# A change to a kernel

A Trainium2 kernel in raw Bass. Each change is traced through the code before it is run; then its result is given, and at the end why.

## The inputs

From the reference program:

~~~python
D_MODEL = 1024
BATCH = 1
SEQ = 256
DEPTH = 2
MLA_HEADS = 4
MLA_NOPE = 128
MLA_ROPE = 64
MLA_V = 128
MLA_Q_RANK = 384
MLA_KV_RANK = 256
ROPE_THETA = 10000.0
DIFF_HEADS = 4
DIFF_QK = 64
DIFF_V = 2 * DIFF_QK
MIX_WIDTH = MLA_HEADS * MLA_V + DIFF_HEADS * DIFF_V
IN_SIZES = (MLA_Q_RANK, MLA_KV_RANK, MLA_ROPE,
            DIFF_HEADS * 2 * DIFF_QK, DIFF_HEADS * 2 * DIFF_QK, DIFF_HEADS * DIFF_V)
IN_COLS = MLA_Q_RANK + MLA_KV_RANK + MLA_ROPE + 3 * DIFF_HEADS * 2 * DIFF_QK
NUM_BUCKETS = 32
MAX_DISTANCE = 128
D_FF_DENSE = 2816
N_EXPERTS = 8
TOP_K = 2
D_FF_EXPERT = 3584
N_DENSE = (DEPTH + 1) // 2
N_MOE = DEPTH // 2
DN_ALPHA = (2 * DEPTH) ** 0.25
DN_BETA = (8 * DEPTH) ** -0.25
BLOCK_Q = 128
PLE_DIM = 256
N_EVEN = (DEPTH + 1) // 2
N_ODD = DEPTH // 2
RG_WIDTH = 512
RG_BLOCKS = 8
RG_BLOCK = RG_WIDTH // RG_BLOCKS
RG_CONV = 4
RG_C = 8.0
ML_HEADS = 4
ML_HEAD_DIM = 128
ML_WIDTH = ML_HEADS * ML_HEAD_DIM
ML_CONV = 4
ML_CHUNK = 64
AT_HEADS = 16
def setup_inputs(seed=0):
    out = dict(first_inputs(seed))
    for name, value in second_inputs(seed + 1).items():
        if name != "x":
            out[name + "_2"] = value
    return out
def setup_inputs(seed=0):
    import zlib
    import numpy as np
    out = dict(_drawn_inputs(seed))
    spreads = {}
    factors = {'mla_q_norm': 8.0,
     'mla_kv_norm': 8.0,
     'diff_lambda': 2.745,
     'diff_norm': 6.262,
     'norm_ple_2': 5.795,
     'rg_b_a_2': 8.0,
     'rg_b_x_2': 8.0,
     'ml_conv_b_2': 7.6,
     'at_q_norm_2': 8.0,
     'at_k_norm_2': 8.0,
     'at_sinks_2': 52.279,
     'ff_conv_b_2': 4.494}
    for name, (base, spread) in spreads.items():
        noise = np.random.default_rng([zlib.crc32(name.encode()), seed]).standard_normal(out[name].shape)
        drawn = base * np.exp(spread * noise) if base else spread * noise
        out[name] = __import__('jax').numpy.asarray(drawn.astype(out[name].dtype))
    for name, factor in factors.items():
        out[name] = (out[name] * factor).astype(out[name].dtype)
    return out
~~~

## The kernel

This version passes the check below. Parts that the changes do not touch are left out, as marked.

~~~python
import math
from contextlib import ExitStack
import numpy as np
import concourse.bass as bass
from concourse import mybir
ALU = mybir.AluOpType
ACT = mybir.ActivationFunctionType
F = mybir.dt.float32
I32 = mybir.dt.int32
FR = mybir.dt.float32r
AX = mybir.AxisListType.X
MUL, ADD, SUB, MAX, MIN = ALU.mult, ALU.add, ALU.subtract, ALU.max, ALU.min
P = 128
CAP = 128
NP = 256 // CAP
NS = 3
NX = 4
NU = 6
# ... lines 19 to 25 left out
SMALLS = [("qn0", 3), ("qn1", 3), ("kvn0", 2), ("kvn1", 2), ("dn0", 1), ("dn1", 1),
# ... lines 27 to 31 left out
def offsets(table):
    at, out = 0, {}
# ... lines 34 to 37 left out
def const_array():
# ... lines 39 to 67 left out
    cs, sn = np.cos(ang).T, np.sin(ang).T
# ... lines 69 to 88 left out
    def tick(self, *names):
        self.n += self.step
        self.name(*names)
        return self.sem, self.step
    def name(self, *names):
        if self.draft:
            self.known.update((x, self.n) for x in names)
    def of(self, name):
        return self.sem, (self.known.get(name, self.step) if self.draft else self.known[name])
    def last(self):
        return self.sem, self.n
class Stream:
    def __init__(self):
        self.loads, self.units, self.un, self.ld = [], [], {}, {}
        self.pos, self.held = 0, {}
    def add(self, name, src, shape, by="cols", ring=NS):
# ... lines 105 to 110 left out
        self.un[name] = [len(self.units), len(self.units) + 1]
# ... lines 112 to 186 left out
    dd = {name: draft.dram_tensor(f"d_{name}", x.shape, x.dtype, kind="Internal").ap() for name, x in d.items()}
# ... lines 188 to 193 left out
        self.w_hi, self.w_lo = sig(f"w_hi{tag}"), sig(f"w_lo{tag}")
        self.landed = [sig(f"w_landed{tag}{i}", 16) for i in range(slots)]
        self.w = w
        self.hi_at = self.lo_at = self.dma_at = 0
def program(nc, ctx, d, out, known, draft):
    T, V, A, G, Y = nc.tensor, nc.vector, nc.scalar, nc.gpsimd, nc.sync
    def sb(name, shape, dt=F):
        return ctx.enter_context(nc.sbuf_tensor(name, shape, dt))
    def sig(name, step=1):
        return Sig(ctx.enter_context(nc.semaphore(name)), step, known.setdefault(name, {}), draft)
    coff, cn = offsets(CONSTS)
    soff, sn = offsets(SMALLS)
    CT = sb("consts", [P, cn])
    SM = sb("smalls", [P, sn])
    X = sb("X", [P, 2, 1024])
    XT = sb("XT", [P, 8, 256])
    LG = sb("LG", [P, 2, 1024])
# ... lines 211 to 213 left out
    XH = sb("xh", [P, 8, 256], FR)
    XL = sb("xl", [P, 8, 256], FR)
# ... lines 216 to 219 left out
    SC = sb("SC", [P, 1024])
    AR = sb("arena", [P, AREA])
    POS = sb("pos", [P, 256], I32)
    BV = sb("bv", [P, 512])
    FL = sb("flag", [P, 8], I32)
# ... lines 225 to 230 stand in the diff
    YHf = YH[:, 0:4, :].rearrange("p a b -> p (a b)")
    YLf = YL[:, 0:4, :].rearrange("p a b -> p (a b)")
    main = Side(sig, "", all_loads(d), NS + NX)
    more = Side(sig, "_again", again_loads(d), NS + NX)
    pe, act, dve, pool = main.pe, main.act, main.dve, main.pool
    un = main.w.un
    x_in = [sig(f"xT_landed{c}", 16) for c in range(4)]
    smalls_in, consts_in, pos_in = sig("smalls_landed", 16), sig("consts_landed", 16), sig("pos_landed", 16)
    ln0_in = sig("ln0_landed", 16)
# ... lines 240 to 245 stand in the diff
        return CT[:, o:o + n]
    def S(name):
        o, n = soff[name]
        return SM[:, o:o + n]
    ident, ones = C("ident"), C("ones")[:, 0:128]
    def ar(o, *shape):
        n = int(np.prod(shape))
        assert o + n <= AREA
        w = AR[:, o:o + n]
        if len(shape) == 2:
            return w.rearrange("p (a b) -> p a b", a=shape[0])
        return w
    def flat(x):
        return x.rearrange("p a b -> p (a b)")
    def heads(x, h):
        return x.rearrange("p (h x) -> p h x", h=h)
    emptied = {b: [] for b in range(8)}
    def bk(b):
        return PSM[:, b, :]
    def pair(i):
        return PSM[:, 2 * i:2 * i + 2, :].rearrange("p a b -> p (a b)")
# ... lines 267 to 272 left out
    def take(b):
        claim_bank(b)
        return bk(b)
    def claim(i):
        claim_bank(2 * i + 1, claim_bank(2 * i))
        return pair(i)
    def empties(b, *by):
        emptied[b] = list(by)
    def drained(i, *by):
        empties(2 * i, *by)
        empties(2 * i + 1, *by)
    def hold_clock(b, n, first=None, second=None):
        ps, w, x = take(b), ones if first is None else first, C("ones") if second is None else second
        for _ in range(n):
            i = T.matmul(ps[:, 0:256], w, x, start=True, stop=True)
        name = ("held", b, pe.n)
        i.then_inc(*pe.tick(name))
        empties(b, (pe, name))
# ... lines 291 to 301 left out
    def unit(s, n):
# ... lines 303 to 306 left out
    def load_to(s, m):
        while s.dma_at < m:
            i = s.dma_at
            src, _, by, q, before, u0 = s.w.loads[i]
            if before is not None:
                Y.wait_ge(*s.w_lo.of(s.w.loads[before][5] + 1))
            elif s is main and q >= NS:
                Y.wait_ge(*pe.of(("m1.T1", "m1.dav1", "m1.aT0", "m1.aav1")[q - NS]))
            Y.dma_start(raw_view(s, i), src).then_inc(*s.landed[q].tick(i))
            s.dma_at += 1
    def hi_to(s, n, end=None):
        while s.hi_at < min(n, len(s.w.units) if end is None else end):
            i = s.hi_at
            m, h = s.w.units[i]
            if h == 0:
                A.wait_ge(*s.landed[s.w.loads[m][3]].of(m))
            if i >= NU:
                A.wait_ge(*s.pe.of(("unit", i - NU)))
            A.activation(unit(s, i)[0], raw_half(s, i), ACT.Copy).then_inc(*s.w_hi.tick(i))
            s.hi_at += 1
    def lo_to(s, n, end=None):
        while s.lo_at < min(n, len(s.w.units) if end is None else end):
            i = s.lo_at
            hi, lo = unit(s, i)
            V.wait_ge(*s.w_hi.of(i))
            V.tensor_tensor(lo, raw_half(s, i), hi.bitcast(F), SUB).then_inc(*s.w_lo.tick(i))
            s.lo_at += 1
    def gemm_a(ps, s, n, c0, x, kn, xw=None):
# ... lines 335 to 345 left out
        T.matmul(ps, x[0], w[0], start=first, stop=False)
        T.matmul(ps, x[0], w[1], start=False, stop=False)
        return T.matmul(ps, x[1], w[0], start=False, stop=last)
    def by_chunks(st):
        return lambda k: [dve.of(f"{st}.x{k // 2}")] if k % 2 == 0 else []
    def by_blocks(st):
        return lambda k: [dve.of(f"{st}.x{t}{k // 4}") for t in range(2)] if k % 4 == 0 else []
# ... lines 353 to 361 left out
        ps = claim(ab[t])
# ... lines 363 to 383 left out
    def act_keep1(st, ab, scale, bias):
        def high(c):
            A.activation(XH[:, 2 * c:2 * c + 2, P:256], XT[:, 2 * c:2 * c + 2, P:256], ACT.Copy).then_inc(*act.tick(f"{st}.h1{c}"))
# ... lines 387 to 424 left out
        ps, hd = claim(i), 2 if two else 1
# ... lines 426 to 433 left out
    def dve_scales(name, i, w, inv_n, eps, at=256):
        ps = pair(i)
# ... lines 436 to 448 left out
    def scales_at(w, at=256):
        return SC[:, at + 2 * w:at + 4 * w].rearrange("p (t n) -> p t n", t=2)
    def spread(ps, r, n, hd):
        m = P // hd
        for t in range(2):
            for h in range(hd):
                i = T.matmul(ps[h * m:(h + 1) * m, t * P:(t + 1) * P],
                             r[:, t, hd * n + h:hd * n + h + 1].to_broadcast([P, m]), ident, start=True, stop=True)
        return i
    def dve_soft(st, u, L, bias_ap, scale, ps, W, sink=None):
# ... lines 459 to 467 left out
        V.tensor_reduce(nm, L, AX, MAX, negate=True).then_inc(*dve.tick(f"{st}.m{u}"))
# ... lines 469 to 517 left out
        A.activation(half(Z, t, 1), half(Z, t, 1), ACT.Identity, scale=y, bias=nb).then_inc(*act.tick(f"{st}.z{t}1"))
# ... lines 519 to 531 left out
    def act_square(st, Z, t, h, ready):
        _, _, _, _, _, _, ss, _ = norm_tiles(t)
        for s, name in ready(t, h):
            A.wait_ge(*s.of(name))
        A.activation(half(Z, t, h), half(X, t, h), ACT.Square, scale=1.0 / 32, accum_out=ss[:, h:h + 1]
                     ).then_inc(*act.tick(f"{st}.sq{t}"))
    def pe_vector(name, i):
        ps = claim(i)
        for k in range(8):
            x = T.matmul(ps[:, k * P:(k + 1) * P], S(name)[:, k:k + 1].to_broadcast([P, P]), ident, start=True, stop=True)
        x.then_inc(*pe.tick(f"{name}.v"))
        drained(i, (act, f"{name}.v"))
    def act_vector(name, i, dst):
        A.wait_ge(*pe.of(f"{name}.v"))
        A.activation(dst, pair(i), ACT.Copy).then_inc(*act.tick(f"{name}.v"))
    def dve_gain(st, Z, t, b, rows):
        V.tensor_tensor(half(Z, t, b), half(X, t, b), rows[:, b * 512:(b + 1) * 512], MUL).then_inc(*dve.tick(f"{st}.z{t}{b}"))
    def pe_rows(st, Z, banks, t, between=None):
# ... lines 550 to 569 left out
        A.activation(junk, half(X, t, b), ACT.Square, scale=1.0 / 32, accum_out=ss[:, b:b + 1]).then_inc(*act.tick(f"{st}.ms"))
# ... lines 571 to 707 left out
    def pe_mixer(l):
        st = f"m{l}"
        U = un[f"{st}.in3"][0]
        def proj(n, b, xw=None):
            ps = take(b)
            for c in range(2):
                chunk(n, c, ps, xw if c == 0 else None)
        def chunk(n, c, ps, xw=None):
# ... lines 716 to 807 left out
        ps = take(1)
# ... lines 809 to 840 left out
        second = up(3, 1)
# ... lines 842 to 847 left out
        ps = claim(0)
# ... lines 849 to 862 left out
        ps, w = claim(2), unit(main, uv)
# ... lines 864 to 922 left out
    def act_mixer(l):
# ... lines 924 to 932 left out
        def latent(n, b):
            A.wait_ge(*pe.of(f"{st}.in{n}"))
            cs = (2 * n, 2 * n + 1) if n < 2 else (4,)
# ... lines 936 to 1170 left out
        G.dma_start(CC, bass.AP(tensor=base.tensor, offset=base.offset, ap=[[1, P], [384, 4], [1, 256]])
                    ).then_inc(*tz_in.tick("tz"))
    def pe_ffn(st, nj, xw, gu, yp, tail, turn, between={}):
# ... lines 1174 to 1204 left out
        last = [(j, c) for j in range(nj - tail, nj) for c in range(2)]
# ... lines 1206 to 1319 left out
    HBA, HBX, HMN, HBO, DIF = SC[:, 992:996], SC[:, 996:1000], SC[:, 1000:1004], SC[:, 1004:1008], SC[0:4, 1008:1016]
# ... lines 1321 to 1325 left out
    def dve_log1p(dst, e, s, q, steps=()):
# ... lines 1327 to 1401 left out
    YE = [x.rearrange("p a b -> p (a b)")[:, 1024:2048] for x in XX]
# ... lines 1403 to 1405 left out
    YB, TB, MB = [PSM[:, 4 + h, :] for h in range(2)], PSM[:, 6, :], PSM[:, 7, :]
    RL, RPOS, RMSK, RGATE, RRANK, RS2 = (SC[:, 512 + 16 * n:528 + 16 * n] for n in range(6))
    PIX, GEFF = SC[:, 1016:1017], SC[:, 908:912]
    XS, YS, G0 = flat(XT[:, 0:4, :]), flat(XT[:, 4:8, :]), ar(4608, 1024)
# ... lines 1410 to 1412 left out
        ps = claim(2)
# ... lines 1414 to 1423 left out
        ps = claim(2)
# ... lines 1425 to 1428 left out
        ps = claim(0)
# ... lines 1430 to 1442 left out
        ps = pair(2)
# ... lines 1444 to 1492 left out
    def dve_places():
        def each(x):
            return x.rearrange("p (r t e) -> p r t e", r=2, t=2)
        kept, at, both, row = EQ[:, 0:16], EQ[:, 16:32], EQ[:, 32:64], EQ[:, 64:96]
# ... lines 1497 to 1499 left out
        V.scalar_tensor_tensor(at.rearrange(te, t=2), C("iota")[:, 0:8].unsqueeze(1).to_broadcast([P, 2, 8]), 128.0,
                               RPOS.rearrange(te, t=2), MUL, ADD).then_inc(*dve.tick())
# ... lines 1502 to 1553 left out
    def by_matrix(s, e):
        return s is more or e == 7
    def pe_experts(s):
# ... lines 1557 to 1605 left out
        def product(e, j, m):
            for n in range(2):
                if (j, m) == (0, 0):
                    T.wait_ge(*s.dve.of(f"xe{e}.{n}"))
                for c, u in enumerate(s.w.un[f"{'gu'[m]}{e}.{j}.{n}"]):
# ... lines 1611 to 1615 left out
                    i.then_inc(*s.pe.tick(("unit", u), f"{'gu'[m]}{e}.{j}"))
        def down(e, j, ns=range(2)):
            T.wait_ge(*s.dve.of(f"hl{e}.{j}"))
            if j == 0 and e > 0:
                T.wait_ge(*(s.dve if by_matrix(s, e - 1) else s.act).of(f"y{e - 1}.1"))
            for n in ns:
                for c, u in enumerate(s.w.un[f"d{e}.{j}.{n}"]):
                    w, o = unit(s, u), (2 * n + c) * P
                    T.wait_ge(*s.w_lo.of(u))
# ... lines 1625 to 1627 left out
                    i.then_inc(*s.pe.tick(("unit", u), f"down{e}.{j}"))
        def down_last():
            T.wait_ge(*s.dve.of("hl7.6"))
            units = [u for n in range(2) for u in s.w.un[f"d7.6.{n}"]]
            for h in range(2):
                for c, u in enumerate(units):
                    w = unit(s, u)
                    if h == 0:
                        T.wait_ge(*s.w_lo.of(u))
# ... lines 1637 to 1678 left out
        for i in range(4):
            drained(i, (s.dve, "end"))
    def act_experts(s):
        end = s.w.moe_end[1]
        def prepared(e):
            A.wait_ge(*s.pe.of(f"st{e}"))
            A.activation(ST[e % 2], MB[:, 0:256], ACT.Copy).then_inc(*s.act.tick())
            A.activation(GC8[:, e:e + 1], MB[:, 256:257], ACT.Copy).then_inc(*s.act.tick(f"st{e}"))
        def gathered(e, b):
            A.wait_ge(*s.pe.of(f"xe{e}.{b}"))
            A.activation(XE[0][:, 4 * b:4 * b + 4, :], gather_bank(e, b).rearrange("p (k c) -> p k c", k=4), ACT.Copy
                         ).then_inc(*s.act.tick(f"xe{e}.{b}"))
        def turned(e, j):
            A.wait_ge(*s.pe.of(f"ht{e}.{j}"))
            A.activation(HH[(e + j) % 2][0], TB, ACT.Copy).then_inc(*s.act.tick(f"hh{e}.{j}"))
# ... lines 1694 to 1699 stand in the diff
            for j in range(7):
                hi_to(s, s.w.un[f"g{e}.{j}.1"][1] + NU, end)
                silu(e, j)
                if (e, j) == (0, 0) and by_matrix(s, 0):
# ... lines 1704 to 1717 left out
            hi_to(s, s.w.un[f"d{e}.5.1"][1] + NU, end)
            if e < 7:
                gathered(e + 1, 1)
            hi_to(s, s.w.un[f"d{e}.6.1"][1] + NU, end)
            if e < 7:
# ... lines 1723 to 1733 stand in the diff
            if s is main and e:
                V.wait_ge(*pe.of("xe0.1"))
# ... lines 1736 to 1742 left out
        def gathered(e, b):
            V.wait_ge(*s.act.of(f"xe{e}.{b}"))
            V.tensor_tensor(XE[1][:, 4 * b:4 * b + 4, :], gather_bank(e, b).rearrange("p (k c) -> p k c", k=4),
                            XE[0][:, 4 * b:4 * b + 4, :].bitcast(F), SUB).then_inc(*s.dve.tick(f"xe{e}.{b}"))
        def turned(e, j):
            V.wait_ge(*s.act.of(f"hh{e}.{j}"))
            V.tensor_tensor(HH[(e + j) % 2][1], TB, HH[(e + j) % 2][0].bitcast(F), SUB).then_inc(*s.dve.tick(f"hl{e}.{j}"))
# ... lines 1750 to 1815 left out
        def last():
            given(7)
            for n in (0, 2, 1, 3):
                scattered(7, n)
            s.dve.name("end")
        return last
    second = {}
    def read_flag(eng):
# ... lines 1824 to 1880 stand in the diff
            for h in range(2):
# ... lines 1882 to 1887 left out
        V.tensor_scalar(v, var, 1e-5, None, ADD).then_inc(*dve.tick())
# ... lines 1889 to 1919 stand in the diff
    HL, HP = [ar(12288, 4, 128), QK[:, 0:4, :]], [ar(13312, 4, 128), QK[:, 4:8, :]]
    R = [ar(12800 + 256 * n, 256)[0:4, :] for n in range(4)]
    IFS, IFE, IFL, IFQ, IFW = (ar(13824 + 16 * n, 2, 8)[:, :, 0:(4 if n else 8)] for n in range(5))
    GC, EM = SC[:, 540:556], SC[:, 556:572]
    DN, ND, DD = SC[:, 576:584], SC[:, 584:592], SC[:, 592:600]
    def pe_hybrid():
        def proj(i, name, between=(), xw=None):
            ps = claim(i)
            for c, u in enumerate(un[f"hy.{name}0"] + un[f"hy.{name}1"]):
                x = gemm_a(ps[:, c * 256:(c + 1) * 256], main, u, 0, XX, 8, xw if c == 0 else None)
# ... lines 1930 to 1936 stand in the diff
            T.wait_ge(*act.of("nm0.k"))
# ... lines 1938 to 1945 stand in the diff
            ps = claim(1)
            T.wait_ge(*dve.of("hy.lf"))
            for t in range(2):
                T.transpose(ps[0:4, t * P:(t + 1) * P], IFS[:, t, 0:4], ident)
                x = T.transpose(ps[0:4, 256 + t * P:256 + (t + 1) * P], IFL[:, t, :], ident)
            x.then_inc(*pe.tick("hy.rows"))
            drained(1, (dve, "hy.ri"))
        def rows_turned():
# ... lines 1954 to 1959 left out
            drained(1, (dve, "hy.gc"))
        def spread_rows():
            for t, i in ((0, 1), (1, 0)):
# ... lines 1963 to 1966 left out
                drained(i, (dve, f"hy.b{t}"))
        def logits():
            for t, i in ((0, 0), (1, 2)):
# ... lines 1970 to 1974 left out
                drained(i, (dve, f"hy.l{t}"))
        def gates():
            for i, name in ((3, "rwa"), (0, "rwx")):
# ... lines 1978 to 1983 left out
                drained(i, (act, f"hy.{name}"))
        def turn(t, i):
# ... lines 1986 to 1991 left out
            drained(i, *([(dve, "hy.p1"), (act, "hy.p1")] if t else [(act, "hy.p0")]))
# ... lines 1993 to 2008 left out
        def norm():
            T.wait_ge(*dve.of("hy.ss.r"))
            ps = claim(2)
            for h in range(4):
# ... lines 2013 to 2019 stand in the diff
        gate_rows()
        proj(2, "k", (None, None, rows_turned, spread_rows))
        proj(3, "gr")
        ps = claim(1)
        for n in range(2):
            for h, u in enumerate(un[f"hy.v{n}"]):
                w = unit(main, u)
                T.wait_ge(*main.w_lo.of(u))
# ... lines 2028 to 2031 left out
                x.then_inc(*pe.tick(("unit", u), "hy.v"))
                if (n, h) == (0, 0):
                    logits()
        drained(1, (dve, "hy.v"))
# ... lines 2036 to 2039 left out
        pe_project("hy", (1, 3), lambda kk: YY if kk < 4 else XX, halves("hyo"), {2: norm},
                   lambda t: pe_rows("nf0", ar(0, 2, 1024), NF, t), early=True)
        drained(1, (dve, "nf0.a01"))
        drained(3, (dve, "nf0.a11"))
# ... lines 2044 to 2057 stand in the diff
                                 ).then_inc(*act.tick(f"hy.{name}t{p}"))
        def conv_tanh(name, o, p):
            s = slice(o + 2 * p, o + 2 * p + 2)
            A.wait_ge(*dve.of(f"hy.{name}c{p}"))
            A.activation(QK[:, s, :], QC[:, s, :], ACT.Tanh, scale=0.5).then_inc(*act.tick(f"hy.{name}s{p}"))
        def weigh_exp(t):
            W = P * (t + 1)
            A.wait_ge(*dve.of(f"hy.b{t}"))
            for h in range(4):
# ... lines 2067 to 2079 stand in the diff
                A.activation(dst[:, c, :], pair(i)[:, c * 256:(c + 1) * 256], ACT.Tanh, scale=0.5, bias=hb[:, c:c + 1]
                             ).then_inc(*act.tick(f"hy.{name}"))
        A.wait_ge(*act.last())
        for f, dst in ((ACT.Exp, AA), (ACT.Tanh, TR)):
            for c in range(4):
                A.activation(dst[:, c, :], TR[:, c, :], f, scale=NSP[:, c:c + 1], bias=NSP[:, c:c + 1]
                             ).then_inc(*act.tick("hy.ta"))
        conv_tanh("q", 0, 0)
        hi_to(main, u0 + 10)
        A.wait_ge(*dve.of("hy.xi"))
# ... lines 2090 to 2096 stand in the diff
        weigh_exp(1)
        conv_tanh("k", 4, 0)
        hi_to(main, u0 + 14)
        conv_tanh("k", 4, 1)
# ... lines 2101 to 2107 stand in the diff
        A.wait_ge(*dve.of("hy.gin"))
        A.activation(flat(GZ), flat(GZ), ACT.Tanh, scale=GELU_C).then_inc(*act.tick("hy.gt"))
        hi_to(main, u0 + 20)
        for c in range(2):
            A.wait_ge(*dve.of("hy.rg"))
            A.activation(YH[:, 2 * c:2 * c + 2, :], MT[:, 2 * c:2 * c + 2, :], ACT.Copy).then_inc(*act.tick(f"hyo.xh{c}"))
        A.wait_ge(*pe.of("hy.T0"))
        A.activation(HP[0], heads(pair(3)[:, 0:512], 4), ACT.Copy).then_inc(*act.tick("hy.p0"))
        A.wait_ge(*pe.of("hy.T1"))
        A.activation(HP[1][:, 2:4, :], heads(pair(2), 4)[:, 2:4, :], ACT.Copy).then_inc(*act.tick("hy.p1"))
        for t in range(2):
            A.wait_ge(*pe.of(f"hy.av{t}"))
            A.activation(MT[:, 4:8, t * P:(t + 1) * P], heads(pair(3)[:, t * 512:(t + 1) * 512], 4), ACT.Copy
                         ).then_inc(*act.tick(f"hy.mt{t}"))
        hi_to(main, u0 + 22)
# ... lines 2123 to 2131 stand in the diff
            A.activation(OO[:, c, :], OO[:, c, :], ACT.Identity, scale=HMN[:, c:c + 1], bias=HMN[:, c:c + 1]
                         ).then_inc(*act.tick("hy.og"))
        hi_to(main, u0 + 24)
        hi_to(main, u0 + 26)
# ... lines 2136 to 2139 left out
    def dve_hybrid():
        u0 = un["hy.xr0"][0] + NU
        mw, rw = S("mcw").rearrange("p (j c) -> p j c", j=4), S("rcw").rearrange("p (j c) -> p j c", j=4)
        def taps(dst, src, w, c, name):
            for s in range(1, 4):
                if s > 1:
# ... lines 2146 to 2151 stand in the diff
                taps(QC[:, c, :], QK[:, c, :], mw, c, f"hy.{name}c{p}")
        def conv_silu(name, o, p):
            s = slice(o + 2 * p, o + 2 * p + 2)
            V.wait_ge(*act.of(f"hy.{name}s{p}"))
            V.scalar_tensor_tensor(QC[:, s, :], QK[:, s, :], 1.0, QC[:, s, :], ADD, MUL).then_inc(*dve.tick(f"hy.{name}"))
        def weigh_in(t):
# ... lines 2158 to 2161 left out
            V.tensor_tensor(HL[t][:, :, 0:W], heads(pair(1 - t)[:, 0:4 * W], 4),
                            C("maskM")[:, 256 - W:256].unsqueeze(1).to_broadcast([P, 4, W]), ADD).then_inc(*dve.tick(f"hy.b{t}"))
# ... lines 2164 to 2170 left out
        def divisors():
# ... lines 2172 to 2180 left out
            V.tensor_tensor(d2, d2, EM.rearrange("p (t n) -> p t n", t=2)[:, :, 4:8], MAX).then_inc(*dve.tick())
            V.wait_ge(*dve.last())
# ... lines 2183 to 2194 stand in the diff
        taps(XC[:, 1, :], XR[:, 1, :], rw, 1, "hy.xc")
        V.wait_ge(*act.of("hy.ife"))
# ... lines 2197 to 2199 left out
        taps(XC[:, 2, :], XR[:, 2, :], rw, 2, "hy.xc")
        taps(XC[:, 3, :], XR[:, 3, :], rw, 3, "hy.xc")
        lo_to(main, u0 + 6)
# ... lines 2203 to 2209 stand in the diff
        V.wait_ge(*dve.last())
        V.tensor_tensor(R[0], pair(1)[0:4, 0:256], R[1], SUB).then_inc(*dve.tick("hy.ri"))
        V.wait_ge(*dve.last())
        V.tensor_tensor_scan(R[2], C("ones")[0:4, :], R[0], -3.0e38, MUL, MAX).then_inc(*dve.tick())
        V.wait_ge(*dve.last())
        V.tensor_tensor(R[3], R[1], R[2], ADD).then_inc(*dve.tick("hy.row3"))
        conv_taps("q", 0, 1)
        conv_silu("q", 0, 0)
# ... lines 2218 to 2229 stand in the diff
        conv_taps("k", 4, 1)
        conv_silu("k", 4, 0)
        lo_to(main, u0 + 14)
        conv_silu("k", 4, 1)
        V.wait_ge(*act.of("hy.sqrt"))
        V.scalar_tensor_tensor(TI, TI, 0.5, TR, MUL, MUL).then_inc(*dve.tick())
# ... lines 2236 to 2242 stand in the diff
        weigh(1)
        V.wait_ge(*act.of("hy.gt"))
        V.scalar_tensor_tensor(GR, GZ, 1.0, GR, ADD, MUL).then_inc(*dve.tick("hy.gelu"))
        lo_to(main, u0 + 18)
        V.wait_ge(*pe.of("hy.if"))
        V.wait_ge(*dve.of("hy.gelu"))
        V.scalar_tensor_tensor(MT[:, 0:4, :], GR, 0.5, XR, MUL, MUL).then_inc(*dve.tick("hy.rg"))
# ... lines 2250 to 2257 stand in the diff
        for c in range(2):
            V.wait_ge(*act.of(f"hyo.xh{c}"))
# ... lines 2260 to 2265 stand in the diff
        V.tensor_tensor(OO, OO, MT[:, 4:8, :], MUL).then_inc(*dve.tick("hy.om2"))
        lo_to(main, u0 + 24)
        lo_to(main, u0 + 26)
        V.wait_ge(*dve.of("hy.om2"))
        V.wait_ge(*pe.of("hy.sp"))
        V.tensor_tensor(MT[:, 4:8, :], OO, heads(pair(2), 4), MUL).then_inc(*dve.tick("hy.mrg"))
# ... lines 2272 to 2275 left out
    WE = [ar(6656 + o, 4, 128 * n) for o, n in ((0, 1), (1024, 2), (512, 1), (2048, 2))]
# ... lines 2277 to 2288 left out
    def pe_values(t):
        if t == 0:
            take(1)
        for h, u in enumerate(un["wi.v"]):
            T.wait_ge(*dve.of(f"nm1.x{t}{h}"))
            T.wait_ge(*main.w_lo.of(u))
# ... lines 2295 to 2297 left out
            if t:
                x.then_inc(*pe.tick(("unit", u), "wi.v"))
        empties(1, (act, "wi.v"))
    def pe_window():
        def qk(n, c, xw=None):
# ... lines 2303 to 2307 left out
            x.then_inc(*pe.tick(("unit", u), f"wi.qk{n}{c // 2}"))
# ... lines 2309 to 2317 left out
        def rope(n):
            for i, b in enumerate(RO_BANKS[n]):
                take(b)
                T.wait_ge(*dve.of(f"wi.g{n}{i}"))
                T.matmul(bk(b), C("rot"), flat(QB[:, 2 * i:2 * i + 2, :]), start=True, stop=True).then_inc(*pe.tick(f"wi.ro{n}"))
                empties(b, (dve, f"wi.ro{n}"))
        def spread_keys():
# ... lines 2325 to 2330 left out
            drained(2, (dve, "wi.k"))
# ... lines 2332 to 2426 left out
    def act_window():
# ... lines 2428 to 2433 left out
        def soft(u):
            nm, sm, sk, _ = soft_cols(u)
            gr, t = u // 2, u % 2
            L = WE[u % 4]
# ... lines 2438 to 2495 left out
    def dve_window():
# ... lines 2497 to 2538 left out
        def maxima(u):
            nm, _, sk, x = soft_cols(u)
            gr, t, L = u // 2, u % 2, WE[u % 4]
# ... lines 2542 to 2636 left out
        st, Z = f"p{l}", ar(8192, 2, 1024)
# ... lines 2638 to 2672 left out
    def dve_ple_rows(l):
        name, o0, Z = f"np{l}", un[f"p{l}.o0"][0], ar(8192, 2, 1024)
        for t in range(2):
            for b in range(2):
                V.wait_ge(*pe.of(f"c{l}.y{t}{b}"))
                V.tensor_tensor(half(X, t, b), half(X, t, b), bank(FFN_Y[l])(t, b), ADD).then_inc(*dve.tick(f"{name}.a{t}{b}"))
# ... lines 2679 to 2688 left out
    def act_ple(l, t, h):
# ... lines 2690 to 2692 left out
        A.activation(half(TG, t, h), res(PLE_O[l], t, h), ACT.Tanh, scale=NH[:, t:t + 1]).then_inc(*act.tick(f"{st}.t{t}{h}"))
    def dve_ple(l, t, h):
# ... lines 2695 to 2700 left out
        V.scalar_tensor_tensor(half(X, t, h), half(TG, t, h), 0.5, half(X, t, h), MUL, ADD
                               ).then_inc(*dve.tick(f"{st}.X{t}{h}"))
    NF, NPB = [(0, 1), (4, 5)], [(2, 3), (6, 7)]
    GAIN = {"nf0": LG[:, 0, :], "np0": LG[:, 1, :], "nf1": flat(XT[:, 0:4, :]), "np1": flat(XT[:, 4:8, :])}
# ... lines 2705 to 2707 left out
    def of(sem, st):
        return lambda t, h: [(sem, f"{st}{t}{h}")]
    def tensor_program():
# ... lines 2711 to 2716 left out
        for t in range(2):
            drained(F0_Y[t], (dve, f"f0ln.a{t}1"))
# ... lines 2719 to 2724 left out
        for i in range(4):
            drained(i, (dve, "end"))
# ... lines 2727 to 2730 left out
        for t in range(2):
            drained(FFN_Y[0][t], (dve, f"np0.a{t}1"))
# ... lines 2733 to 2737 left out
        for t in range(2):
            drained(FFN_Y[1][t], (dve, f"np1.a{t}1"))
        pe_ple(1, None)
    def scalar_program():
        hi_to(main, 1)
        for c in range(4):
            A.wait_ge(*x_in[c].of("all"))
            act_x("m0i", c)
        act_mixer(0)
        act_ffn("f0", 11, 2, act_swiglu)
# ... lines 2748 to 2755 stand in the diff
            st, o2 = f"c{l}", un[f"p{l}.o2"][0] + NU
            act_rows_norm(f"nf{l}", NF, [ar(8192 + 512 * n, 512) for n in range(4)],
                          lambda: hi_to(main, un[f"{st}.g0"][0] + 4))
            act_vector(("nf1", "np1")[l], 0, GAIN[("nf1", "np1")[l]])
# ... lines 2760 to 2779 left out
    def vector_program():
# ... lines 2781 to 2791 left out
        dve_hybrid()
        for l in range(2):
# ... lines 2794 to 2799 stand in the diff
            dve_ple_rows(l)
            dve_rows_scale(f"np{l}", NV, NR, NW1, NW2)
# ... lines 2802 to 2804 left out
            if l == 0:
                Z = ar(2048, 2, 1024)
# ... lines 2807 to 2817 left out
                lo_to(main, un["wi.qk2a"][1] + 1)
                dve_window()
# ... lines 2820 to 2829 stand in the diff
        load_to(main, 1)
        for c in range(4):
            Y.dma_start(XT[:, 2 * c:2 * c + 2, :], d["xT"][256 * c:256 * c + 256, :].rearrange("(k p) n -> p k n", p=P)
                        ).then_inc(*x_in[c].tick("all"))
        Y.dma_start(SM[:, :], d["smalls"]).then_inc(*smalls_in.tick("all"))
        load_to(main, 2)
        Y.dma_start(CT[:, :], d["consts"]).then_inc(*consts_in.tick("all"))
        load_to(main, 5)
        Y.dma_start(X[:, :, :], d["x"].rearrange("(t p) n -> p t n", p=P)).then_inc(*res_in.tick("all"))
        load_to(main, 7)
        Y.dma_start(LG[:, 0, :], d["ln1_g0"].partition_broadcast(P)).then_inc(*ln0_in.tick())
        load_to(main, 8)
        Y.dma_start(LG[:, 1, :], d["ln1_b0"].partition_broadcast(P)).then_inc(*ln0_in.tick(("ln", 0)))
        load_to(main, 9)
        Y.dma_start(POS[:, :], d["positions"].partition_broadcast(P)).then_inc(*pos_in.tick("all"))
        Y.dma_start(BV[:, :], d["b_v"].partition_broadcast(P)).then_inc(*b_v_in.tick("all"))
# ... lines 2846 to 2850 left out
        for t in range(2):
            for h in range(2):
                Y.wait_ge(*dve.of(f"p1.X{t}{h}"))
                Y.dma_start(out[t * P:(t + 1) * P, h * 512:(h + 1) * 512], half(X, t, h)).then_inc(*out_done.tick("all"))
        Y.wait_ge(*out_done.of("all"))
# ... lines 2856 to 2956 left out
~~~

## The check

Each version is built for the chip and then run in the instruction-level simulator with its race detector on. The run must end, and the outputs must be finite and agree with the reference within bounds. A version can fail by a data race, a semaphore race, a deadlock, NaN or inf, wrong values, a read of memory that it has not written, or a refusal by the build. The simulator fills memory that was never written with NaN and refuses most reads of bytes that still belong to an earlier tile. The race detector takes semaphore waits and drains, with what follows from them, as order. Queue order serves between TensorE's matmuls and transposes, except in the row-tile case below; on another engine it does not order a compute instruction's write after an earlier compute instruction's read, whatever the distance. It also counts as data races, when nothing orders them, two engines on one PSUM bank and 32-partition quadrant, reads included; two matmuls from different row tiles of one tiling mode into one bank and quadrant; and two Pool instructions in which different Q7 cores both read or both write the same 16 partitions, the cores being counted from each operand's start partition. A wait on an engine's compute instruction covers its earlier compute instructions. Most reads of SBUF or PSUM bytes last written under another tensor's name are refused, padding included.

## Change 1, to the kernel above

~~~diff
--- before.py
+++ after.py
@@ -225,6 +225,7 @@
     IDX = sb("idx", [P, 8], I32)
     XD = nc.dram_tensor("token_rows", (1536, 1024), F, kind="Internal").ap()
     YD = nc.dram_tensor("expert_rows", (896, 1024), F, kind="Internal").ap()
+    VD = nc.dram_tensor("gain_rows", (2, 1024), F, kind="Internal").ap()
     PSM = ctx.enter_context(nc.psum_tensor("psum", [P, 8, 512], F))
     XX, YY, CK = (XH, XL), (YH, YL), (YH[:, 3:5, :], YL[:, 3:5, :])
     MT = XT
@@ -240,6 +241,7 @@
     b_v_in = sig("bv_landed", 16)
     filled, sent, rows_in, rows_out = (sig(f"{x}_landed", 16) for x in ("fill", "sent", "rows_in", "rows_out"))
     back_in = [sig(f"back{n}_landed", 16) for n in range(4)]
+    gain_rows = sig("gain_rows_landed", 16)
     res_in, ln_in, tz_in, out_done = sig("x_landed", 16), sig("ln_landed", 16), sig("tz_landed", 16), sig("out_landed", 16)
     def C(name):
         o, n = coff[name]
@@ -1694,6 +1696,12 @@
         def silu(e, j):
             A.wait_ge(*s.pe.of(f"g{e}.{j}"))
             A.activation(TH[(e + j) % 2], GU[(e + j) % 2][0], ACT.Silu).then_inc(*s.act.tick(f"g{e}.{j}"))
+        def ys(e):
+            for h in range(2):
+                y = YE[0] if by_matrix(s, e) else YS
+                if e == 7:
+                    A.wait_ge(*s.pe.of(f"down7.6.{h}"))
+                A.activation(y[:, h * 512:(h + 1) * 512], YB[h], ACT.Copy).then_inc(*s.act.tick(f"y{e}.{h}"))
         gathered(0, 0)
         gathered(0, 1)
         for e in range(8):
@@ -1723,11 +1731,9 @@
                 A.wait_ge(*s.pe.of(f"down{e}.6"))
             if not by_matrix(s, e) and e > 0:
                 A.wait_ge(*rows_out.of(e - 1))
-            for h in range(2):
-                y = YE[0] if by_matrix(s, e) else YS
-                if e == 7:
-                    A.wait_ge(*s.pe.of(f"down7.6.{h}"))
-                A.activation(y[:, h * 512:(h + 1) * 512], YB[h], ACT.Copy).then_inc(*s.act.tick(f"y{e}.{h}"))
+            if e < 7:
+                ys(e)
+        return lambda: ys(7)
     def dve_experts(s, o):
         end = s.w.moe_end[1]
         def select(e):
@@ -1824,57 +1830,75 @@
         eng.wait_ge(*dve.of("mo.flag"))
         second[eng.engine] = eng.value_load(FL[0:1, 1:2])
     def again(eng, body):
-        eng.wait_ge(*dve.of("end"))
         with eng.If(second[eng.engine] == 1):
+            eng.wait_ge(*dve.of("end"))
             body()
             eng.wait_ge(*more.dve.of("end"))
+    def again_act(last):
+        at, hi, made = act.n, main.w_hi.n, main.hi_at
+        with A.If(second[A.engine] == 1):
+            last()
+            act_experts(more)()
+            A.wait_ge(*more.dve.of("end"))
+            hi_to(main, un["hy.xr0"][1] + 1)
+        act.n, main.w_hi.n, main.hi_at = at, hi, made
+        with A.Else():
+            hi_to(main, un["hy.xr0"][1] + 1)
+            last()
     def again_dve(last):
-        at = dve.n
+        at, lo, made = dve.n, main.w_lo.n, main.lo_at
         with V.If(second[V.engine] == 1):
             last()
             dve_experts(more, CAP)()
             V.wait_ge(*more.dve.of("end"))
-        dve.n = at
+            lo_to(main, un["hy.xr0"][1] + 1)
+        dve.n, main.w_lo.n, main.lo_at = at, lo, made
         with V.Else():
+            lo_to(main, un["hy.xr0"][1] + 1)
             last()
     N2 = SC[:, 0:48].rearrange("p (t n) -> p t n", t=2)
-    NM0, NM0D = flat(XT[:, 0:4, :]), ar(2048, 2, 128)
+    RBH, BIF = ar(14080, 256), ar(13920, 8)
+    def nm0_turned(k):
+        return bk(4 + k // 2)[:, k % 2 * 256:k % 2 * 256 + 256]
     def pe_out():
-        pe_vector("nm0", 2)
-        pe_vector("nf0", 0)
-        pe_vector("np0", 1)
-        hold_clock(7, 9)
-        Z = ar(0, 2, 1024)
+        hold_clock(2, 20)
         for b in range(2):
             for t in range(2):
-                ps = take(4 + 2 * t + b)
-                T.wait_ge(*dve.of(f"nm0.z{t}{b}"))
-                T.wait_ge(*dve.of("nm0.d"))
-                for k in range(4):
-                    x = T.matmul(ps[:, k * P:(k + 1) * P], Z[:, t, (4 * b + k) * P:(4 * b + k + 1) * P], NM0D[:, t, :],
-                                 start=True, stop=True)
+                if t == 0:
+                    claim(2 + b)
+                T.wait_ge(*dve.of(f"moln.X{t}{b}"))
+                for k in range(4 * b, 4 * b + 4):
+                    x = T.transpose(nm0_turned(k)[:, t * P:(t + 1) * P], X[:, t, k * P:(k + 1) * P], ident)
                 x.then_inc(*pe.tick(f"nm0.T{t}{b}"))
-                empties(4 + 2 * t + b, (dve, f"nm0.x{t}{b}"), (act, f"nm0.k{t}{b}"))
+                if t:
+                    drained(2 + b, (dve, f"nm0.x{4 * b + 3}"), (act, f"nm0.k{4 * b + 3}"))
+                if (b, t) != (1, 1):
+                    hold_clock(2, 3)
     def act_out():
-        act_vector("nm0", 2, NM0)
-        for t in range(2):
-            for h in range(2):
-                act_square("nm0", ar(8192, 2, 1024), t, h, of(dve, "moln.X"))
-        hi_to(main, un["hy.xr0"][1] + 1)
-        act_vector("nf0", 0, GAIN["nf0"])
-        act_vector("np0", 1, GAIN["np0"])
-        for b in range(2):
+        g = S("nm0")
+        def square(t, h):
+            act_square("nm0", ar(8192, 2, 1024), t, h, of(dve, "moln.X"))
+        def high(b):
             for t in range(2):
                 A.wait_ge(*pe.of(f"nm0.T{t}{b}"))
-                A.activation(XH[:, 4 * b:4 * b + 4, t * P:(t + 1) * P], heads(bk(4 + 2 * t + b), 4), ACT.Copy
-                             ).then_inc(*act.tick(f"nm0.h{t}{b}"))
-        for b in range(2):
-            for t in range(2):
-                A.wait_ge(*dve.of(f"nm0.x{t}{b}"))
-                A.activation(XT[:, 4 * b:4 * b + 4, t * P:(t + 1) * P], heads(bk(4 + 2 * t + b), 4), ACT.Copy
-                             ).then_inc(*act.tick(f"nm0.k{t}{b}", "nm0.k"))
+            for k in range(4 * b, 4 * b + 4):
+                A.activation(XH[:, k, :], nm0_turned(k), ACT.Copy, scale=g[:, k:k + 1]).then_inc(*act.tick(f"nm0.h{k}"))
+        hi_to(main, un["hy.xr0"][0] + NU)
+        square(0, 0)
+        square(1, 0)
+        high(0)
+        square(0, 1)
+        high(1)
+        square(1, 1)
+        A.wait_ge(*gain_rows.of("all"))
+        for n in range(2):
+            A.dma_start(LG[:, n, :], VD[n].partition_broadcast(P)).then_inc(*ln_in.tick("gains"))
+        for k in range(8):
+            A.wait_ge(*dve.of(f"nm0.x{k}"))
+            A.activation(XT[:, k, :], nm0_turned(k), ACT.Copy, scale=g[:, k:k + 1]).then_inc(*act.tick(f"nm0.k{k}", "nm0.k"))
     def dve_out():
         var, y, x1, hv, v = (N2[:, :, n] for n in (13, 14, 15, 16, 20))
+        g = S("nm0")
         V.wait_ge(*dve.of("end"))
         for t in range(2):
             stats = norm_tiles(t)[0]
@@ -1889,31 +1913,22 @@
         rsqrt(y, v, x1, hv)
         V.wait_ge(*dve.last())
         V.wait_ge(*ln_in.of(("ln", 3)))
-        for t, h in ((0, 0), (0, 1), (1, 0), (1, 1)):
+        for t, h in ((0, 0), (1, 0), (0, 1), (1, 1)):
             c = slice(h * 512, (h + 1) * 512)
             x = half(X, t, h)
             V.scalar_tensor_tensor(x, half(ACC, t, h), N2[:, t, 12:13], LG[:, 0, c], SUB, MUL).then_inc(*dve.tick())
             V.wait_ge(*dve.last())
             V.scalar_tensor_tensor(x, x, N2[:, t, 14:15], LG[:, 1, c], MUL, ADD).then_inc(*dve.tick(f"moln.X{t}{h}"))
-        V.wait_ge(*act.of("nm0.v"))
-        V.wait_ge(*dve.last())
-        for h in range(2):
-            for t in range(2):
-                dve_gain("nm0", ar(0, 2, 1024), t, h, NM0)
+        for k in range(8):
+            V.wait_ge(*act.of(f"nm0.h{k}"))
+            V.scalar_tensor_tensor(XL[:, k, :], nm0_turned(k), g[:, k:k + 1], XH[:, k, :].bitcast(F), MUL, SUB
+                                   ).then_inc(*dve.tick(f"nm0.x{k}"))
+        lo_to(main, un["hy.xr0"][0] + 4)
         for t in range(2):
             V.wait_ge(*act.of(f"nm0.sq{t}"))
         V.scalar_tensor_tensor(v, N2[:, :, 18], 1e-6, N2[:, :, 19], ADD, ADD).then_inc(*dve.tick())
         rsqrt(y, v, x1, hv)
-        V.wait_ge(*dve.last())
-        for t in range(2):
-            V.tensor_scalar(NM0D[:, t, :], ident, N2[:, t, 14:15], None, MUL).then_inc(*dve.tick("nm0.d"))
-        lo_to(main, un["hy.xr0"][1] + 1)
-        for b in range(2):
-            for t in range(2):
-                V.wait_ge(*act.of(f"nm0.h{t}{b}"))
-                s = slice(t * P, (t + 1) * P)
-                V.tensor_tensor(XL[:, 4 * b:4 * b + 4, s], heads(bk(4 + 2 * t + b), 4), XH[:, 4 * b:4 * b + 4, s].bitcast(F), SUB
-                                ).then_inc(*dve.tick(f"nm0.x{t}{b}"))
+        dve.name("nm0.r")
     XR, GR, QK, GZ, OO = ar(0, 4, 256), ar(1024, 4, 256), ar(2048, 8, 256), ar(5120, 4, 256), ar(5120, 4, 256)
     HV, XC, QC = ar(4096, 2, 512), ar(6144, 4, 256), ar(7168, 8, 256)
     TR, TI, AA = ar(9216, 4, 256), ar(10240, 4, 256), ar(11264, 4, 256)
@@ -1930,7 +1945,12 @@
                 x.then_inc(*pe.tick(("unit", u), f"hy.{name}"))
                 if c < len(between) and between[c]:
                     between[c]()
-            drained(i, (act, f"hy.{name}"))
+            drained(i, (dve, f"hy.{name}f1"))
+        def token_factor():
+            ps = take(2)
+            T.wait_ge(*dve.of("nm0.r"))
+            spread(ps[:, 0:256], N2[:, :, 14:15], 0, 1).then_inc(*pe.tick("nm0.rb"))
+            empties(2, (act, "nm0.rb"))
         def gate_inputs():
             ps, wif = claim(1), S("wif").rearrange("p (k n) -> p k n", k=8)
             T.wait_ge(*dve.of("par"))
@@ -1938,8 +1958,8 @@
             for t in range(2):
                 o = ps[:, t * 8:(t + 1) * 8]
                 for k in range(8):
-                    T.matmul(o, XT[:, k, t * P:(t + 1) * P], wif[:, k, :], start=k == 0, stop=False)
-                x = T.matmul(o, ones[0:4, :], DIF, start=False, stop=True)
+                    T.matmul(o, XT[:, k, t * P:(t + 1) * P], wif[:, k, :], start=k == 0, stop=k == 7)
+            x = T.matmul(ps[:, 16:24], ones[0:4, :], DIF, start=True, stop=True)
             x.then_inc(*pe.tick("hy.if"))
             drained(1, (dve, "hy.ifs"))
         def gate_rows():
@@ -2013,7 +2033,7 @@
                 x = spread(ps[:, h * 256:(h + 1) * 256], scales_at(4), h, 1)
             x.then_inc(*pe.tick("hy.sp"))
             drained(2, (dve, "hy.mrg"))
-        proj(0, "xr", xw=by_blocks("nm0"))
+        proj(0, "xr", (None, None, token_factor), xw=lambda k: [dve.of(f"nm0.x{k}")])
         gate_inputs()
         proj(2, "q")
         gates()
@@ -2044,14 +2064,14 @@
     def act_hybrid():
         bn, u0 = S("bin"), un["hy.xr0"][0] + NU
         mw, rw = S("mcw").rearrange("p (j c) -> p j c", j=4), S("rcw").rearrange("p (j c) -> p j c", j=4)
-        def proj(i, name, dst, n0, cs=range(4)):
-            A.wait_ge(*pe.of(f"hy.{name}"))
-            for c in cs:
-                A.activation(dst[:, c, :], pair(i)[:, c * 256:(c + 1) * 256], ACT.Identity, bias=bn[:, n0 + c:n0 + c + 1]
+        def proj(name, dst, n0, p):
+            A.wait_ge(*dve.of(f"hy.{name}f{p}"))
+            for c in (2 * p, 2 * p + 1):
+                A.activation(dst[:, c, :], dst[:, c, :], ACT.Identity, bias=bn[:, n0 + c:n0 + c + 1]
                              ).then_inc(*act.tick(f"hy.{name}"))
-        def conv(i, name, dst, src, n0, w, b, o):
+        def conv(name, dst, src, n0, w, b, o):
             for p in range(2):
-                proj(i, name, src[:, o:o + 4, :], n0, (2 * p, 2 * p + 1))
+                proj(name, src[:, o:o + 4, :], n0, p)
                 A.wait_ge(*act.last())
                 for c in (o + 2 * p, o + 2 * p + 1):
                     A.activation(dst[:, c, :], src[:, c, :], ACT.Identity, scale=w[:, 3, c:c + 1], bias=b[:, c:c + 1]
@@ -2067,13 +2087,15 @@
                 A.activation(HL[t][:, h, 0:W], HL[t][:, h, 0:W], ACT.Exp, bias=GC[:, t * 8 + h:t * 8 + h + 1]
                              ).then_inc(*act.tick(f"hy.e{t}"))
         hi_to(main, u0 + 2)
+        A.wait_ge(*pe.of("nm0.rb"))
+        A.activation(RBH, bk(2)[:, 0:256], ACT.Copy).then_inc(*act.tick("nm0.rb"))
         hi_to(main, u0 + 4)
-        conv(0, "xr", XC, XR, 0, rw, S("rcb"), 0)
+        conv("xr", XC, XR, 0, rw, S("rcb"), 0)
         A.wait_ge(*dve.of("hy.ifa"))
         A.activation(IFE, IFW, ACT.Exp).then_inc(*act.tick("hy.ife"))
         hi_to(main, u0 + 6)
         hi_to(main, u0 + 8)
-        conv(2, "q", QC, QK, 8, mw, S("mcb"), 0)
+        conv("q", QC, QK, 8, mw, S("mcb"), 0)
         for i, name, dst, hb in ((3, "rwa", TR, HBA), (0, "rwx", TI, HBX)):
             A.wait_ge(*pe.of(f"hy.{name}"))
             for c in range(4):
@@ -2090,7 +2112,7 @@
         A.activation(flat(XC), flat(AA), ACT.Square).then_inc(*act.tick("hy.a2"))
         conv_tanh("q", 0, 1)
         hi_to(main, u0 + 12)
-        conv(2, "k", QC, QK, 12, mw, S("mcb"), 4)
+        conv("k", QC, QK, 12, mw, S("mcb"), 4)
         A.wait_ge(*dve.of("hy.gc"))
         A.activation(EM, GC, ACT.Exp).then_inc(*act.tick("hy.em"))
         weigh_exp(0)
@@ -2101,7 +2123,8 @@
         A.wait_ge(*dve.of("hy.om"))
         A.activation(flat(TR), flat(TR), ACT.Sqrt, scale=-1.0).then_inc(*act.tick("hy.sqrt"))
         hi_to(main, u0 + 16)
-        proj(3, "gr", GR, 4)
+        proj("gr", GR, 4, 0)
+        proj("gr", GR, 4, 1)
         A.wait_ge(*act.last())
         A.activation(flat(GZ), flat(GR), ACT.Square, scale=math.sqrt(0.044715)).then_inc(*act.tick("hy.g2"))
         hi_to(main, u0 + 18)
@@ -2123,9 +2146,9 @@
         A.wait_ge(*act.of("hy.mt1"))
         A.wait_ge(*dve.of("hy.aa"))
         A.activation(AA, MT[:, 4:8, :], ACT.Square).then_inc(*act.tick("hy.sq"))
-        A.wait_ge(*pe.of("hy.oo"))
         for c in range(4):
-            A.activation(OO[:, c, :], pair(0)[:, c * 256:(c + 1) * 256], ACT.Tanh, scale=0.5, bias=HBO[:, c:c + 1]
+            A.wait_ge(*dve.of(f"hy.oof{c // 2}"))
+            A.activation(OO[:, c, :], OO[:, c, :], ACT.Tanh, scale=0.5, bias=HBO[:, c:c + 1]
                          ).then_inc(*act.tick("hy.oo"))
         A.wait_ge(*act.last())
         for c in range(4):
@@ -2146,6 +2169,10 @@
                     V.wait_ge(*dve.last())
                 V.scalar_tensor_tensor(dst[:, s:256], src[:, 0:256 - s], w[:, 3 - s, c:c + 1], dst[:, s:256], MUL, ADD
                                        ).then_inc(*dve.tick(name))
+        def factor(i, name, dst, p):
+            V.wait_ge(*pe.of(("unit", un[f"hy.{name}{p}"][1])))
+            V.tensor_tensor(dst[:, 2 * p:2 * p + 2, :], heads(pair(i)[:, p * 512:(p + 1) * 512], 2),
+                            RBH.unsqueeze(1).to_broadcast([P, 2, 256]), MUL).then_inc(*dve.tick(f"hy.{name}f{p}"))
         def conv_taps(name, o, p):
             V.wait_ge(*act.of(f"hy.{name}t{p}"))
             for c in (o + 2 * p, o + 2 * p + 1):
@@ -2183,12 +2210,20 @@
             V.tensor_scalar(DN, DN, 1e18, 1e-3, MIN, MUL).then_inc(*dve.tick())
             V.wait_ge(*dve.last())
             V.tensor_tensor(DD, DN, DN, MUL).then_inc(*dve.tick("hy.dd"))
+        lo_to(main, u0)
+        V.wait_ge(*act.of("nm0.rb"))
+        factor(0, "xr", XR, 0)
         lo_to(main, u0 + 2)
+        factor(0, "xr", XR, 1)
         lo_to(main, u0 + 4)
         V.wait_ge(*act.of("hy.xrt0"))
         taps(XC[:, 0, :], XR[:, 0, :], rw, 0, "hy.xc")
         V.wait_ge(*pe.of("hy.if"))
-        V.tensor_copy(IFS, pair(1)[:, 0:16].rearrange("p (t n) -> p t n", t=2)).then_inc(*dve.tick("hy.ifs"))
+        V.tensor_copy(BIF, pair(1)[:, 16:24]).then_inc(*dve.tick())
+        V.wait_ge(*dve.last())
+        for t in range(2):
+            V.scalar_tensor_tensor(IFS[:, t, :], pair(1)[:, t * 8:(t + 1) * 8], N2[:, t, 14:15], BIF, MUL, ADD
+                                   ).then_inc(*dve.tick("hy.ifs"))
         V.wait_ge(*dve.last())
         dve_min_abs(IFW, IFS[:, :, 4:8])
         dve.name("hy.ifa")
@@ -2203,7 +2238,9 @@
         for _ in log1p:
             pass
         V.scalar_tensor_tensor(IFL, IFS[:, :, 4:8], 0.0, IFL, MIN, SUB).then_inc(*dve.tick("hy.lf"))
+        factor(2, "q", QK, 0)
         lo_to(main, u0 + 8)
+        factor(2, "q", QK, 1)
         conv_taps("q", 0, 0)
         V.wait_ge(*pe.of("hy.rows"))
         V.tensor_tensor_scan(R[1], C("ones")[0:4, :], pair(1)[0:4, 256:512], 0.0, MUL, ADD).then_inc(*dve.tick())
@@ -2218,12 +2255,14 @@
         V.wait_ge(*act.of("hy.rwx"))
         V.scalar_tensor_tensor(TI, TI, 1.0, XC, ADD, MUL).then_inc(*dve.tick("hy.xi"))
         lo_to(main, u0 + 10)
+        factor(2, "k", QK[:, 4:8, :], 0)
         conv_silu("q", 0, 1)
         V.wait_ge(*pe.of("hy.gc"))
         V.tensor_scalar(GC, pair(1)[:, 0:16], -1.0, None, MUL).then_inc(*dve.tick("hy.gc"))
         V.wait_ge(*act.of("hy.a2"))
         V.scalar_tensor_tensor(TR, XC, 1.0, TR, ADD, MUL).then_inc(*dve.tick("hy.om"))
         lo_to(main, u0 + 12)
+        factor(2, "k", QK[:, 4:8, :], 1)
         weigh_in(0)
         weigh_in(1)
         conv_taps("k", 4, 0)
@@ -2236,7 +2275,9 @@
         V.wait_ge(*dve.last())
         for c in range(4):
             V.tensor_tensor_scan(XR[:, c, :], AA[:, c, :], TI[:, c, :], 0.0, MUL, ADD).then_inc(*dve.tick("hy.aa"))
+        factor(3, "gr", GR, 0)
         lo_to(main, u0 + 16)
+        factor(3, "gr", GR, 1)
         V.wait_ge(*act.of("hy.g2"))
         V.scalar_tensor_tensor(GZ, GZ, 1.0, GR, ADD, MUL).then_inc(*dve.tick("hy.gin"))
         weigh(0)
@@ -2250,8 +2291,9 @@
         lo_to(main, u0 + 20)
         V.wait_ge(*pe.of("hy.v"))
         V.wait_ge(*b_v_in.of("all"))
-        V.tensor_tensor(HV, pair(1).rearrange("p (t n) -> p t n", t=2), BV[:, :].unsqueeze(1).to_broadcast([P, 2, 512]), ADD
-                        ).then_inc(*dve.tick("hy.v"))
+        for t in range(2):
+            V.scalar_tensor_tensor(HV[:, t, :], pair(1)[:, t * 512:(t + 1) * 512], N2[:, t, 14:15], BV[:, :], MUL, ADD
+                                   ).then_inc(*dve.tick("hy.v"))
         V.wait_ge(*pe.of("hy.T1"))
         V.tensor_copy(HP[1][:, 0:2, :], heads(pair(2), 4)[:, 0:2, :]).then_inc(*dve.tick("hy.p1"))
         divisors()
@@ -2260,6 +2302,8 @@
             V.tensor_tensor(YL[:, 2 * c:2 * c + 2, :], MT[:, 2 * c:2 * c + 2, :], YH[:, 2 * c:2 * c + 2, :].bitcast(F), SUB
                             ).then_inc(*dve.tick(f"hyo.x{c}"))
         lo_to(main, u0 + 22)
+        factor(0, "oo", OO, 0)
+        factor(0, "oo", OO, 1)
         V.wait_ge(*dve.of("hy.dd"))
         dve_scales("hy.ss", 2, 4, 1.0 / 128, DD)
         V.wait_ge(*act.of("hy.og"))
@@ -2748,8 +2792,7 @@
         act_norm_x("f0ln", ar(4096, 2, 1024), (0, 3), S("g20"), S("b20"))
         act_mixer(1)
         act_router()
-        act_experts(main)
-        again(A, lambda: act_experts(more))
+        again_act(act_experts(main))
         act_out()
         act_hybrid()
         for l in range(2):
@@ -2794,6 +2837,8 @@
             st = f"c{l}"
             o = ("hy", "wi")[l]
             op = ((1, 3), (1, 3))[l]
+            if l == 0:
+                V.wait_ge(*ln_in.of("gains"))
             dve_rows_norm(f"nf{l}", NF, ar(0, 2, 1024), GAIN[f"nf{l}"], lambda t, h: res(op, t, h), of(pe, f"{o}.r"), True)
             dve_ffn(st, 12, 1, FFN_GU[l], dve_conv(st, l, FFN_GU[l]))
             lo_to(main, un[f"{st}.d11"][0] + NU)
@@ -2820,10 +2865,16 @@
         for t in range(2):
             for h in range(2):
                 dve_ple(1, t, h)
+    def pool_gains():
+        G.wait_ge(*smalls_in.of("all"))
+        for n, name in enumerate(("nf0", "np0")):
+            o = soff[name][0]
+            G.dma_start(VD[n].rearrange("(k p) -> p k", p=P), SM[:, o:o + 8], allow_slow_non_contiguous=True).then_inc(*gain_rows.tick("all"))
     def gpsimd_program():
         pool_bias()
         pool_ln("m0ln", ar(0, 2, 1024), 0, "f0.hl0")
         pool_rows()
+        pool_gains()
         pool_ln("f0ln", ar(4096, 2, 1024), 1, "f0ln.x3")
         pool_experts()
     def sync_program():
~~~

### Trace

Step 1. The hunks, in order.
- VD, a DRAM tensor (2, 1024), and gain_rows, a DMA semaphore, are added.
- act_experts: the last expert's copy out of YB becomes a returned closure, `ys(7)`.
- `again`: the wait on dve "end" moves inside the If. again_act is new, and again_dve gains lo_to in both arms with counters restored.
- RBH ar(14080, 256), BIF ar(13920, 8) and nm0_turned (banks 4 to 7, two 256-column chunks per bank) are added. pe_out transposes X directly. act_out and dve_out split chunks k = 0..7 into XH, XL and XT.
- pe_hybrid adds token_factor on bank 2, and the DIF matmul goes to columns 16:24. Drains name `f1` on dve.
- act_hybrid and dve_hybrid: projections leave PSUM through `factor`, times RBH. The bias is added in place on A. v and IFS take the token factor from N2[:, t, 14:15].
- scalar_program calls again_act. vector_program waits on ln_in "gains". pool_gains writes VD.

Step 2. again_act counters. `at, hi, made = act.n, main.w_hi.n, main.hi_at` is taken after act_experts(main) has been traced up to expert 7. The If arm ticks y7.0, y7.1 and two w_hi. The three are then restored and the Else arm ticks the same four. Both arms leave the same totals and the same names, so later waits agree. again_dve restores dve.n, w_lo.n and lo_at likewise.

Step 3. Does act_experts(more) need the dropped `A.wait_ge(*dve.of("end"))`? Its first calls are `gathered(0, 0)` and `gathered(0, 1)`, which wait on more.pe "xe0.b". If the tensor body runs through `again`, that queue has already waited on main's dve "end" inside its If. A's later writes, including the first six hi units, which have no `i >= NU` wait against main's readers, therefore follow the end of main's experts. The tensor call line is left out, but `again`'s body shows the wait.

Step 4. Else-arm deadlock. Let N be un["hy.xr0"][0], with the hybrid's units taken to follow the experts' directly. A makes units N and N+1, which wait on units N-6 and N-5 of expert 7's down products. Neither depends on `last()`. V's lo_to waits on those w_hi values, then runs `last()`. No cycle appears.

Step 5. Weight pacing in act_out and act_hybrid. `hi_to(main, un["hy.xr0"][0] + NU)` makes N..N+5, waiting on units up to N-1, which the experts consumed. V reaches N+4 in dve_out, then issues "nm0.r", then reaches u0 = N+6. PE needs N..N+2 before token_factor, which waits on "nm0.r". V has issued that without needing anything from "nm0.rb". A's hi_to(u0 + 2) waits on PE units N and N+1, then on "nm0.rb". This does not lock.

Step 6. pe_out banks. `claim(2 + b)` takes banks 4,5 for b = 0 and 6,7 for b = 1. hold_clock uses bank 2, so it does not touch them. Trips: (b,t) = (0,0) writes columns 0:128 and 256:384 of banks 4 and 5. (0,1) writes the other halves. (1,1) ends in bank 7. Each transpose overwrites only its own columns; the clearing of has_written bits leaves data alone, and nothing accumulates here. A's `high(b)` waits for both T0b and T1b, so PE has left the pair of banks before A reads it.

Step 7. A and V on one bank. nm0_turned(k) is `bk(4 + k // 2)[:, k % 2 * 256:...]`, so k = 0 and 1 share bank 4, 2 and 3 bank 5, 4 and 5 bank 6, 6 and 7 bank 7. In high(b), A issues four reads without waits between them:
`A.activation(XH[:, k, :], nm0_turned(k), ACT.Copy, scale=g[:, k:k + 1]).then_inc(*act.tick(f"nm0.h{k}"))`.
V does:
`V.wait_ge(*act.of(f"nm0.h{k}"))` then `V.scalar_tensor_tensor(XL[:, k, :], nm0_turned(k), ...)`.
Is V's x4 ordered with A's h5? The wait for h4 covers h4 and what A did before it. h5 is issued after h4, with no wait on x4. V never waits on h5 before x4. So x4 and h5 both read bank 6 on all 128 partitions, unordered.

Step 8. Could another chain order them? h5's only waits are T01 and T11, which hang on moln.X01 and X11, all earlier than x0 on V. Nothing in h5's past contains x4, and nothing in x4's past contains h5. For k = 0, x0 follows X11 on V, but h1 follows T10, so X11 orders neither with the other; timing may separate them there. For k = 4 even timing does not help: h4 cannot run before T11, the last transpose, V then waits on h4, and A goes straight to h5. The Trainium skill's PSUM page says ScalarE and VectorE reading one bank and quadrant at once collide, whichever columns they touch.

Step 9. The same in the final loop. k4 waits on `nm0.x4` and reads bank 6; V's x5 reads bank 6 and waits only on h5. These too are unordered. For k = 0, however, A reaches its wait only after high(1), square(1,1) and the gain DMAs, so time may part them there. The removed code gave each (t,b) its own bank, with h, then x, then k in a chain, so no such pair existed there.

Step 10. factor against A. In factor, V reads two chunks from one whole bank, `pair(i)[:, p * 512:(p + 1) * 512]`, after PE's second unit of that bank. A now works from SBUF. PE meanwhile writes the other bank of the pair. That is clean.

Step 11. token_factor and gate_inputs. Bank 2 was last held by PE's clock matmuls, and `empties(2, (act, "nm0.rb"))` makes claim(1) wait for A's copy to RBH. Columns 16:24 of bank 2 are written with start, after the other two groups have finished, so cleared bits harm nothing. V reads after "hy.if".

Step 12. Gains. A's DMAs into LG follow square(1,1), which waits on moln.X for t = 1, h = 1, so V's reads of LG are over. gain_rows counts both Pool DMAs and the wait is for the full count. ln_in is shared with left-out loads; V had waited on ("ln", 3) before X. Lines that would show later ln_in ticks are left out.

Step 13. Arena. RBH ends at column 14336 and `assert o + n <= AREA` guards it; AREA is left out. IFW ends at 13904, below BIF at 13920. The scalar operands g[:, k:k + 1] are [P, 1] fp32, a form ScalarE and VectorE take. Each V instruction has one PSUM tensor input.

Step 14. Weighing. The counters, pacing and gain path close on the printed lines. The unordered reads of banks 4 to 7 by A and V in the nm0 split exist on every schedule, and the check counts reads included. Nothing printed would fail earlier, save an unseen AREA limit. The forecast is a data race: a PSUM bank conflict between nm0.h{k+1} and nm0.x{k} for even k.

Verdict before the run: it fails with a data race (chance of passing: 5 in 100).

### Result

The version failed with a data race.

~~~text
PsumBankConflict: PSUM bank conflict (core 0): DVE READ(psum) and the earlier Activation READ(psum) both use PSUM bank 4, partitions 0-31, and nothing orders them: the earlier instruction is Activation instruction #1175 and engine DVE is only synchronized with Activation instructions through #1174.
Prior Instruction I-30391 : ACT Activation out=[dt.float32r@xh_set+256:[[2048, 128], [1, 256]]] in=[dt.float32@psum_set+2304:[[4096, 128], [1, 256]], 0, dt.float32@smalls_set+141:[[1088, 128], [1, 1]], 0] func=ActivationFunctionType.Copy  update:S[act_done]++1
Current Instruction I-23957 : DVE TensorScalarPtr wait:S[act_done]>=360 out=[dt.float32r@xl_set:[[2048, 128], [1, 256]]] in=[dt.float32@psum_set+2048:[[4096, 128], [1, 256]], dt.float32@smalls_set+140:[[1088, 128], [1, 1]], dt.float32@xh_set:[[2048, 128], [1, 256]]] op0=AluOpType.mult reverse0=False op1=AluOpType.subtract reverse1=False apply_transpose=False is_tensor_scalar_addr=False is_scalar_tensor_tensor=True is_tensor_tensor_scan=False negate_second_output=False  update:S[dve_done]++1
~~~

## Trying a fix

Steps 7 and 8 found it: Activation #1175 is nm0.h1 (xh+256, smalls 141), DVE waits only through #1174, nm0.h0, and reads bank 4 for nm0.x0. Step 9's k4 against x5 is the same slip. Each reader must wait for the odd chunk of its bank.

~~~diff
--- before.py
+++ after.py
@@ -1895,5 +1895,5 @@
             A.dma_start(LG[:, n, :], VD[n].partition_broadcast(P)).then_inc(*ln_in.tick("gains"))
         for k in range(8):
-            A.wait_ge(*dve.of(f"nm0.x{k}"))
+            A.wait_ge(*dve.of(f"nm0.x{k | 1}"))
             A.activation(XT[:, k, :], nm0_turned(k), ACT.Copy, scale=g[:, k:k + 1]).then_inc(*act.tick(f"nm0.k{k}", "nm0.k"))
     def dve_out():
@@ -1921,5 +1921,5 @@
             V.scalar_tensor_tensor(x, x, N2[:, t, 14:15], LG[:, 1, c], MUL, ADD).then_inc(*dve.tick(f"moln.X{t}{h}"))
         for k in range(8):
-            V.wait_ge(*act.of(f"nm0.h{k}"))
+            V.wait_ge(*act.of(f"nm0.h{k | 1}"))
             V.scalar_tensor_tensor(XL[:, k, :], nm0_turned(k), g[:, k:k + 1], XH[:, k, :].bitcast(F), MUL, SUB
                                    ).then_inc(*dve.tick(f"nm0.x{k}"))
~~~

Per bank the order becomes h even, h odd, both x, both k, so ACT and DVE never hold one of banks 4 to 7 unordered. No count or space changes. The waits cannot lock: all h precede the k loop on A, and all x need only h. The risk is a second fault in unprinted parts: the arena span of RBH, or loads freed by the moved wait on dve end. Chance of passing: 76 in 100.

The patched version passed the check.

The pass confirms that the two waits together remove every conflict the simulator sees on its path; neither was run alone, and the patched version was not run on a chip. The patch cures the fault. It gives up only the overlap of ACT and DVE inside one bank, which was the fault, and keeps the rest of the change. The forecast's worry about RBH and the freed loads rested on left-out lines.

## Why change 1 failed

The deciding rule is that ACT and DVE on one bank and 32-partition quadrant conflict even when both only read, and at disjoint columns; the check and the Trainium skill's PSUM page both give it. Before the change each (t, b) had a bank of its own, with h, x and k in a chain.

A chip would be harmed where the reads overlap: the skill measured ScalarE read with VectorE read raising `PSUM_COLLISION` and returning wrong data. For k = 4 nothing holds h5 back while h4 releases x4, but V has x0 to x3 to issue after X11 before it comes to x4, so whether x4 and h5 overlap depends on timing, and this was not run.

The trace in hindsight. Step 7 decided it, and step 9 and the ordering argument of step 8 hold with it. Step 8 goes too far where it says that for k = 4 even timing does not help: V still has x0 to x3 to issue after X11, so it may reach the wait on h4 late, and h5 may be over before x4 starts. The pair is unordered, but an overlap is not certain. The run reported the k = 0 pair, which step 8 left to timing ("timing may separate them there"); the checker judges order. Step 5 miscounts: `again_act` has already made units N and N+1 in either arm, so the `hi_to` call in `act_out` makes only N+2 to N+5. Step 9's pair, k4 against x5 in bank 6, is closed in the patched version, where k4 waits for x5. That version's pass also settles, for the simulator only and for the arm of the If that the run took, the doubts about counters, pacing, the gain DMAs and AREA. Steps 3, 4, 12 and 13 leaned on left-out lines: the tensor call, the unit order, later `ln_in` ticks and AREA.

To carry over. When a change packs several chunks into one PSUM bank and two engines read it chunk by chunk, check that every access by one engine is ordered with every access by the other to that bank and 32-partition quadrant, reads included. A wait on the same chunk alone covers the chunks of that bank that the other engine read earlier, but leaves those it reads later unordered.
